# A change to a kernel

A Trainium2 kernel in raw Bass. Each change is traced through the code before it is run; then its result is given, and at the end why.

## The inputs

From the reference program:

~~~python
D_MODEL = 1024
BATCH = 1
SEQ = 256
DEPTH = 1
GRID_W = 64
CTX_LEN = 256
NORM_EPS = 1e-6
N_MOD = 6
NA_HEADS = 16
NA_HEAD_DIM = 64
NA_WIDTH = NA_HEADS * NA_HEAD_DIM
NA_KH = 8
NA_KW = 16
ROPE_BASE = 10000.0
SSD_WIDTH = 2 * D_MODEL
SSD_HEAD_DIM = 64
SSD_HEADS = SSD_WIDTH // SSD_HEAD_DIM
SSD_GROUPS = 4
SSD_STATE = 128
SSD_CONV = 5
SSD_CHUNK = 128
SSD_XBC = SSD_WIDTH + 2 * SSD_GROUPS * SSD_STATE
N_EXPERTS = 16
EXPERT_FF = 2048
EC_CAPACITY_FACTOR = 2
IN_COLS = 3 * NA_WIDTH + SSD_WIDTH + SSD_XBC + 2 * SSD_HEADS + 2 * D_MODEL
DEPTH_2 = 2
HEAD_DIM = 64
A_HEADS = 4
A_VDIM = 2 * HEAD_DIM
B_HEADS = 8
B_BRANCHES = ((128, 1), (512, 4), (2048, 16))
B_BLOCK = 128
C_HEADS = 16
C_Q_RANK = 384
C_KV_RANK = 256
C_NOPE = 64
C_ROPE = 32
C_VDIM = 64
C_SCALE = (C_NOPE + C_ROPE) ** -0.5
IDX_HEADS = 8
IDX_DIM = 64
IDX_ROPE = 32
TOPK_MAX = 256
Q_BLOCK = 128
D_FF = 4 * D_MODEL
PLE_DIM = 256
ROPE_THETA = 10000.0
EPS = 1e-6
N_EVEN = (DEPTH_2 + 1) // 2
F32 = jnp.float32
def setup_inputs(seed=0):
    out = dict(first_inputs(seed))
    for name, value in second_inputs(seed + 1).items():
        if name != "x":
            out[name + "_2"] = value
    return out
def setup_inputs(seed=0):
    import zlib
    import numpy as np
    out = dict(_drawn_inputs(seed))
    spreads = {}
    factors = {'norm_post_ffn': 3.268,
     'na_rpb': 7.136,
     'ssd_d_skip': 4.442,
     'g_cq_2': 2.743,
     'g_ckv_2': 5.435}
    for name, (base, spread) in spreads.items():
        noise = np.random.default_rng([zlib.crc32(name.encode()), seed]).standard_normal(out[name].shape)
        drawn = base * np.exp(spread * noise) if base else spread * noise
        out[name] = jnp.asarray(drawn.astype(out[name].dtype))
    for name, factor in factors.items():
        out[name] = (out[name] * factor).astype(out[name].dtype)
    return out
~~~

## The kernel

This version passes the check below. Parts that the changes do not touch are left out, as marked.

~~~python
from contextlib import ExitStack
import numpy as np
import concourse.bass as bass
from concourse import mybir
F32 = mybir.dt.float32
F32R = mybir.dt.float32r
ALU = mybir.AluOpType
ACT = mybir.ActivationFunctionType
AX = mybir.AxisListType
P = 128
L = 256
TT = L // P
D = 1024
KT = D // P
# ... lines 15 to 24 left out
NE, FF, CAP = 16, 2048, 32
# ... lines 26 to 29 left out
DFF = 4096
# ... lines 31 to 96 left out
def layouts(v):
# ... lines 98 to 138 left out
    for n, kt in (("gate", 2), ("up", 2), ("down", 4)):
# ... lines 140 to 161 left out
def build(nc, d, out):
    es = ExitStack()
    with es:
        def sb(name, shape, dt=F32):
            return es.enter_context(nc.sbuf_tensor(name, shape, dt))
        def sem(name):
            return es.enter_context(nc.semaphore(name))
# ... lines 169 to 174 left out
        def parts_in_work(name, shape, at):
            return nc.alloc_sbuf_tensor_at(name, shape, F32R, offset=work_at + 4 * at)
# ... lines 177 to 197 left out
        bank = [es.enter_context(nc.psum_tensor(f"bank{i}", [P, 512], F32)) for i in range(8)]
# ... lines 199 to 211 left out
            def take(self, *dims):
                n = int(np.prod(dims))
                v = work[:, self.at:self.at + n]
                self.at += n
                assert self.at <= self.end, self.at
                if len(dims) == 1:
                    return v
                names = "abcde"[:len(dims)]
                return v.rearrange(f"p ({' '.join(names)}) -> p {' '.join(names)}", **dict(zip(names, dims)))
        first_in, pcol_in, ctx_in = sem("first_in"), sem("pcol_in"), sem("ctx_in")
        tables_in = sem("tables_in")
        N_TABLES = 5
        x_in = sem("x_in")
        slot_full = [sem(f"slot_full{i}") for i in range(SLOTS)]
        chunk_used = sem("chunk_used")
        stage_end = sem("stage_end")
        gemm_ready, gemm_freed = sem("gemm_ready"), sem("gemm_freed")
        rows_ready = sem("rows_ready")
        dve_step, act_step, pool_step = sem("dve_step"), sem("act_step"), sem("pool_step")
        grow_in, grow_loaded = sem("grow_in"), sem("grow_loaded")
        sT_ready, ada_ready, ada_copied, ada_cols = (sem(n) for n in (
            "sT_ready", "ada_ready", "ada_copied", "ada_cols"))
        eps_pads_ready = sem("eps_pads_ready")
        gdiag_ready, grow_ready = sem("gdiag_ready"), sem("grow_ready")
        sq_done, std_done, xn_done, tr_ready = (sem(n) for n in ("sq_done", "std_done", "xn_done", "tr_ready"))
        post_squared, post_gained, post_std, x_done, norm_std, norm_done, turn_ready, hn_made = (sem(n) for n in (
            "post_squared", "post_gained", "post_std", "x_done", "norm_std", "norm_done", "turn_ready", "hn_made"))
        raw_ready, swap_ready, swap_freed, rope_done = (sem(n) for n in (
            "raw_ready", "swap_ready", "swap_freed", "rope_done"))
        bias_in = [sem(f"bias_in{i}") for i in range(BIASES)]
        att_scores, att_biased, att_exp, att_probs, att_turned, att_copied, att_out, att_stored = (sem(n) for n in (
            "att_scores", "att_biased", "att_exp", "att_probs", "att_turned", "att_copied", "att_out", "att_stored"))
        counts = {}
        def stepper(eng, s):
            def link(ins):
                counts[id(s)] = counts.get(id(s), 0) + 1
                ins.then_inc(s, 1)
                eng.wait_ge(s, counts[id(s)])
            return link
# ... lines 251 to 260 left out
        GROUP, groups = {}, 0
# ... lines 262 to 324 left out
        UPS, DOWNS = DFF // 256, DFF // 512
# ... lines 326 to 328 left out
        pp_ready, pp_taken = sem("pp_ready"), sem("pp_taken")
        def second_layer_chunks(l, w_o):
            rows_chunks(f"o{l}", w_o)
            chunk(f"pp{l}", d["w_ple_proj"][l, 0, 0], 2, D, (pp_ready, 4 * (l + 1)))
            for i in range(UPS):
                chunk(f"up{l}{i}", d["w_mlp_in"][l, 0, i], KT, 256,
                      (gemm_ready, GROUP[f"up{l}"] + 2 * i + 2), True)
# ... lines 336 to 362 left out
        hi_made, lo_made = sem("hi_made"), sem("lo_made")
# ... lines 364 to 367 left out
        def split_upper(act, name):
            c = CHUNK[name]
            act.wait_ge(slot_full[c % SLOTS], slot_count(c))
            act.copy(halves_of(name, ring_parts)[1], halves_of(name, ring)[0]).then_inc(hi_made, 1)
        def split_lower(dve, name):
            lo, hi = halves_of(name, ring_parts)
            dve.wait_ge(hi_made, SPLIT.index(name) + 1)
            dve.tensor_tensor(lo, halves_of(name, ring)[0], hi, ALU.subtract).then_inc(lo_made, 1)
        PIECE = 512
        def split_lower_pool(pool, name):
            lo, hi = halves_of(name, ring_parts)
# ... lines 379 to 381 left out
            for c in range(0, kt * n, PIECE):
                ins = pool.tensor_tensor(lo[:, c:c + PIECE], whole[:, c:c + PIECE], hi[:, c:c + PIECE], ALU.subtract)
# ... lines 384 to 388 left out
        def split_chunk(pe, name):
            _, kt, n, _ = chunks[CHUNK[name]]
            pe.wait_ge(lo_made, SPLIT.index(name) + 1)
            lo, hi = (x.rearrange("p (t n) -> p t n", t=kt) for x in halves_of(name, ring_parts))
            return hi, lo
        def product3(pe, out, a, b, start, stop):
            pe.matmul(out, a[0], b[0], start=start, stop=False)
            pe.matmul(out, a[0], b[1], start=False, stop=False)
            return pe.matmul(out, a[1], b[0], start=False, stop=stop)
# ... lines 398 to 402 left out
        def feat_groups(pe, name, blocks, rows, t0, t1, first, n_groups, ready=None):
            for i in range(n_groups):
# ... lines 405 to 409 left out
                for k in range(KT):
                    if ready is not None and i == 0:
                        ready(pe, k)
                    last = product3(pe, bank[n % 4][:, 0:t1 - t0], [x[:, k, c:c + P] for x in w], [x[:, k, t0:t1] for x in rows],
                                    k == 0, k == KT - 1)
                last.then_inc(gemm_ready, 1)
        def token_groups(pe, name, rows, tiles, first):
            for u in range(2):
                w = split_chunk(pe, f"{name}_{u}")
                for i in range(tiles):
# ... lines 420 to 422 left out
                    for k in range(4):
                        last = product3(pe, bank[n % 4][:, :], [x[:, 4 * u + k, i * P:(i + 1) * P] for x in rows], [x[:, k, :] for x in w],
# ... lines 425 to 453 left out
        def rows_product(pe, name, rows, before_last):
            for t in range(TT):
                for h in range(2):
# ... lines 457 to 461 left out
                    for k in range(KT):
                        last = pe.matmul(bank[4 + 2 * t + h][:, :], rows[:, k, t * P:(t + 1) * P], w[:, k, :], start=k == 0, stop=k == KT - 1)
                    last.then_inc(rows_ready, 1)
        def rows_product3(pe, name, rows, before_last):
            for t in range(TT):
                for h in range(2):
                    for u in range(2):
                        if t == TT - 1 and h == 1 and u == 1:
                            before_last(pe)
                        w = split_chunk(pe, f"{name}{h}{u}")
                        for k in range(4):
                            last = product3(pe, bank[4 + 2 * t + h][:, :], [x[:, 4 * u + k, t * P:(t + 1) * P] for x in rows],
                                            [x[:, k, :] for x in w], u == 0 and k == 0, u == 1 and k == 3)
                    last.then_inc(rows_ready, 1)
        MERGE, EXPERTS, ATTENTION, MLP, PLE, LATENT = range(6)
# ... lines 477 to 486 stand in the diff
                act.wait_ge(ready, n)
                square = act.activation(junk[h], src, ACT.Square, accum_out=small[:, c + h:c + h + 1])
                if squared is None:
                    link(square)
                else:
                    square.then_inc(squared, 1)
# ... lines 493 to 499 left out
        def norm_dve(dve, end, t):
            link = stepper(dve, dve_step)
# ... lines 502 to 531 left out
        def turned_tile(dve, end, t, mul=None, parts=False):
            link = stepper(dve, dve_step)
            for j in range(2):
# ... lines 535 to 544 left out
                link(dve.tensor_tensor(hn_hi[:, 4 * j:4 * j + 4, t * P:(t + 1) * P], src, m, ALU.mult))
                for k in range(4):
                    i = 4 * j + k
                    ins = dve.scalar_tensor_tensor(hn_lo[:, i, t * P:(t + 1) * P], src[:, k, :], mul[:, i:i + 1],
                                                   hn_hi[:, i, t * P:(t + 1) * P], ALU.mult, ALU.subtract)
# ... lines 550 to 571 left out
        def residual(dve, end, tmp, t):
            link = stepper(dve, dve_step)
# ... lines 574 to 577 left out
            for h in range(2):
                x = x_halves[t][h]
                dve.scalar_tensor_tensor(x, tmp[:, 2 * t + h, :], small[:, c:c + 1], x, ALU.mult, ALU.add).then_inc(x_done, 1)
# ... lines 581 to 601 left out
        hT_hi = parts_in_work("hT_hi", [P, KT, 2 * L], 0)
# ... lines 603 to 614 left out
        whole_made, upper_made = sem("whole_made"), sem("upper_made")
        x_taken, ctx_taken, x_made, ctx_made = sem("x_taken"), sem("ctx_taken"), sem("x_made"), sem("ctx_made")
        mul1_ready, first_halves = sem("mul1_ready"), sem("first_halves")
# ... lines 618 to 620 left out
        def first_norm(dve, i, src, xn):
            link = stepper(dve, dve_step)
# ... lines 623 to 635 left out
        def whole_rows(dve, i, k):
            dve.tensor_scalar((x_whole, c_whole)[i][:, k, :], (xT, cT)[i][:, k, :], mul1[:, i, k:k + 1],
                              (mod, modc)[i][:, k:k + 1], ALU.mult, ALU.add).then_inc(whole_made, 1)
        def lower_rows(eng, i, k, made):
            eng.wait_ge(whole_made, KT * i + k + 1)
            eng.wait_ge(upper_made, KT * i + k + 1)
            eng.tensor_tensor(hT_lo[:, k, i * L:(i + 1) * L], (x_whole, c_whole)[i][:, k, :], hT_hi[:, k, i * L:(i + 1) * L],
                              ALU.subtract).then_inc(made, 1)
        def ada_act(act):
# ... lines 645 to 653 left out
            hi, whole = halves_of("q0_0", ring_parts)[1], halves_of("q0_0", ring)[0]
            act.copy(hi[:, 0:1024], whole[:, 0:1024]).then_inc(first_halves, 1)
            act.copy(hi[:, 1024:2048], whole[:, 1024:2048]).then_inc(hi_made, 1)
# ... lines 657 to 665 left out
        def take_ctx(act, g):
            act.wait_ge(tr_ready, 4 + g + 1)
            act.copy(cT[:, 2 * g:2 * g + 2, :], bank[6 + g % 2][:, :].rearrange("p (k l) -> p k l", k=2)).then_inc(ctx_taken, 1)
# ... lines 669 to 673 left out
        def ada_pool(pool):
            lo, hi = halves_of("q0_0", ring_parts)
            whole = halves_of("q0_0", ring)[0]
            pool.wait_ge(hi_made, 1)
            for c in range(1024, 2048, PIECE):
                ins = pool.tensor_tensor(lo[:, c:c + PIECE], whole[:, c:c + PIECE], hi[:, c:c + PIECE], ALU.subtract)
# ... lines 680 to 683 left out
        def ada_set(pe, i, b, row=0):
# ... lines 685 to 687 left out
            for k in range(KT):
                j = k % 4
                last = pe.matmul(b[32 * j:32 * j + 32, :], sT[:, k, left:left + 32], w[:, k, :], start=k < 4 and row == 0, stop=k >= 4,
                                 tile_position=(0, 32 * j), skip_group_check=True)
            return last
        def ada_turn(pe, rows, b, at):
            for i in range(4):
                c = at + 2 * ADA_SET * i
                last = pe.matmul(b[:, c:c + 2 * ADA_SET], rows[:, i * P:(i + 1) * P], pick[:, :], start=True, stop=True)
# ... lines 697 to 714 left out
        def ada_dve(dve):
            link = stepper(dve, dve_step)
# ... lines 717 to 720 left out
            link(dve.tensor_reduce(pick[:, :], p4[:, 0:2 * ADA_SET, :], AX.X, ALU.add))
# ... lines 722 to 728 left out
            lo, hi = halves_of("q0_0", ring_parts)
            dve.wait_ge(first_halves, 1)
            dve.tensor_tensor(lo[:, 0:1024], halves_of("q0_0", ring)[0][:, 0:1024], hi[:, 0:1024], ALU.subtract).then_inc(lo_made, 1)
# ... lines 732 to 734 left out
            link(dve.tensor_tensor(by_block(mod[:, 0:n]), turned_cols(bank[4], 0, 0), by_block(pc("b_ada", 0, n)), ALU.add))
            dve.scalar_tensor_tensor(mul1[:, 0, :], mod[:, 8:16], 1.0, pc("pre_mix", 0, 8), ALU.add, ALU.mult).then_inc(mul1_ready, 1)
# ... lines 737 to 743 left out
            link(dve.tensor_tensor(by_block(modc[:, :]), turned_cols(bank[4], 0, 1), by_block(pc("b_ada", 0, n)), ALU.add))
            dve.scalar_tensor_tensor(mul1[:, 1, :], modc[:, 8:16], 1.0, pc("pre_mix", 0, 8), ALU.add, ALU.mult).then_inc(mul1_ready, 1)
# ... lines 746 to 751 left out
        def ada_rest_dve(dve):
            link = stepper(dve, dve_step)
# ... lines 754 to 756 left out
            for h in range(2):
                link(dve.tensor_tensor(by_block(mod[:, n0 + n * h:n0 + n * h + n]), turned_cols(bank[5], L + 2 * n * h, 0),
                                       by_block(pc("b_ada", n0 + n * h, n)), ALU.add))
            link(dve.scalar_tensor_tensor(mul2[:, :], mod[:, 32:40], 1.0, pc("pre_ffn", 0, 8), ALU.add, ALU.mult))
# ... lines 761 to 764 left out
            link(dve.tensor_reduce(router_sum, moved.rearrange("p k e -> p e k"), AX.X, ALU.add))
# ... lines 766 to 776 left out
        def grow_out(copy, eng, i):
            for h in range(2):
                eng.wait_ge(grow_ready, 2 * i + h + 1)
                copy(grow[:, 512 * h:512 * h + 512], bank[4 + h][:, :]).then_inc(grow_in, 1)
# ... lines 781 to 791 left out
        def rope_act(act, group, extra=None):
# ... lines 793 to 797 left out
            if extra is not None:
                dst, src = extra
                link = stepper(act, act_step)
                link(act.copy(dst, src))
            act.copy(raw[:, n % 2, :], gemm_bank(group)[:, 0:L]).then_inc(gemm_freed, 1)
# ... lines 803 to 809 left out
        def roped_groups(pe, name, rows, t1, swap, between, ready=None, extra={}):
            n = GROUP[name]
            for b in range(4):
                feat_groups(pe, name, b, rows, 0, t1, n + b, 1, ready if b == 0 else None)
# ... lines 814 to 819 left out
        def rope_dve(dve, cos, sin, outs):
            link = stepper(dve, dve_step)
# ... lines 822 to 829 left out
            for i, (dst, p0, p1) in enumerate(outs):
                ins = dve.tensor_tensor(dst, rp[p0:p1, 0, :], rp[p0:p1, 1, :], ALU.add)
# ... lines 832 to 878 left out
        def att_dve(dve, A, after, lam_of=None, between={}):
            link = stepper(dve, dve_step)
            n = A.units * A.parts
            def bias(i):
# ... lines 883 to 887 left out
                dve.tensor_tensor_reduce(out=A.s(i)[:, 0:w], in0=A.score_bank(i)[:, 0:w], in1=A.bias(u), scale=-A.scale, scalar=3e38,
                                         op0=ALU.add, op1=ALU.min, accum_out=stat[:, LEAST, i % SOFT:i % SOFT + 1]).then_inc(att_biased, 1)
            def probs(i):
# ... lines 891 to 898 left out
                else:
                    dve.scalar_tensor_tensor(pr, e, share, lam_of[1][:, 0:w], ALU.mult, ALU.add).then_inc(att_probs, 1)
# ... lines 901 to 919 left out
        def att_act(act, A, turned_free, between={}):
            n = A.units * A.parts
            for step in range(n + TURN):
# ... lines 923 to 932 left out
                if 0 <= i < n and i % A.parts == A.parts - 1:
# ... lines 934 to 937 left out
                    act.copy(A.turned(u), A.turned_bank(u)[:, 0:k * P].rearrange("p (k q) -> p k q", q=P)).then_inc(att_copied, 1)
# ... lines 939 to 1002 left out
        def first_queries(pe):
            x = [t[:, :, 0:L] for t in hT]
            def add(w, b, k, i, first=False, last=False):
                return pe.matmul(bank[b][:, 0:L], w[:, k, b % 2 * P:b % 2 * P + P], x[i][:, k, :], start=first, stop=last,
                                 skip_group_check=True)
            def parts(name):
                lo, hi = (v.rearrange("p (t n) -> p t n", t=KT) for v in halves_of(name, ring_parts))
                return hi, lo
            hi, lo = parts("q0_0")
            pe.wait_ge(hi_made, SPLIT.index("q0_0") + 1)
            for k in range(KT):
                pe.wait_ge(upper_made, k + 1)
                for b in (0, 1):
                    add(hi, b, k, 0, first=k == 0)
            pe.wait_ge(lo_made, SPLIT.index("q0_0") + 1)
            for k in range(KT):
                if k == KT // 2:
                    pe.wait_ge(first_halves, 2)
                for b in (0, 1):
                    add(lo, b, k, 0)
            for k in range(KT):
                pe.wait_ge(x_made, k + 1)
                for b in (0, 1):
                    last = add(hi, b, k, 1, last=k == KT - 1)
                    if k == KT - 1:
                        last.then_inc(gemm_ready, 1)
            hi, lo = parts("q0_1")
# ... lines 1030 to 1083 left out
        def first_half_act(act):
# ... lines 1085 to 1103 left out
            act.copy(ada_more[:, 0, :], bank[7][:, :]).then_inc(ada_copied, 1)
# ... lines 1105 to 1107 left out
        def take_values(act, hf):
            for i in range(4):
                g = GROUP[f"v{hf}"] + i
                act.wait_ge(gemm_ready, g + 1)
                act.copy(v_na[:, i, :], bank[g % 4][:, :]).then_inc(gemm_freed, 1)
# ... lines 1113 to 1174 left out
        def second_rest_act(act):
# ... lines 1176 to 1180 left out
            act.copy(ada_more[:, 1, :], bank[5][:, :]).then_inc(ada_copied, 1)
# ... lines 1182 to 1286 left out
        (dt_rest, dt_table, dt_ready, acs_at_ready, acs_done, dt_made, at_done, ctxw_done,
         sums_out) = (sem(n) for n in (
            "dt_rest", "dt_table", "dt_ready", "acs_at_ready", "acs_done", "dt_made", "at_done",
            "ctxw_done", "sums_out"))
        (pad_zero, conv_done, conv_silu, xt_ready, xt_done, xw_done, h0_ready, h0_done, yoff_ready, yoff_done, cb_ready,
         cb_done, seg_lowered, seg_exp, seg_done, y_ready, y_gated, y_sq, y_tot, y_std, y_norm) = (sem(n) for n in (
# ... lines 1293 to 1295 left out
        abc_in = [sem(f"abc_in{i}") for i in range(2)]
# ... lines 1297 to 1307 left out
        merged = sem("merged")
        o_gates_y_rounded, o_y_made = sem("o_gates_y_rounded"), sem("o_y_made")
# ... lines 1310 to 1314 left out
        row_turned, row_turned_act = sem("row_turned"), sem("row_turned_act")
# ... lines 1316 to 1327 left out
        def dt_rows_act(act):
            act.wait_ge(dt_made, 1)
            act.copy(dtT, bank[5][0:2 * SSD_HEADS, 0:2 * L]).then_inc(dt_table, 1)
# ... lines 1331 to 1370 left out
        def dt_exponents_dve(dve):
# ... lines 1372 to 1374 left out
            dve.tensor_tensor(dt_x, ps, heads[:, 64:128].unsqueeze(1).broadcast_to([P, 4, 64]), ALU.add).then_inc(gemm_freed, 1)
            dve.wait_ge(gemm_freed, n + 1)
            dve.scalar_tensor_tensor(dt_na, dt_x, -1.0, dt_x, ALU.mult, ALU.min).then_inc(dt_rest, 1)
        def dt_quotients_dve(dve):
            link = stepper(dve, dve_step)
            dve.wait_ge(dt_table, 3)
            dve.tensor_scalar(dt_u, dt_e, 1.0, None, ALU.add).then_inc(dt_rest, 1)
# ... lines 1382 to 1424 left out
        def pair_product(pe, g, blk):
# ... lines 1426 to 1430 left out
            for t in range(TT):
                pe.matmul(o[:, t * P:(t + 1) * P], yoff[:, t, blk * P:(blk + 1) * P], ident, start=t == 0, stop=False,
                          skip_group_check=True)
# ... lines 1434 to 1532 left out
        def ssd_act(act):
# ... lines 1534 to 1556 left out
            def take_block(g, b):
# ... lines 1558 to 1564 left out
                act.copy(cin[:, m % 2, 0:s, 2:L + 2], gemm_bank(n)[:, 0:s * L].rearrange("p (s l) -> p s l", s=s)).then_inc(gemm_freed, 1)
# ... lines 1566 to 1578 left out
            def take_b_rows(g):
                act.wait_ge(xt_ready, 5 * g + 5)
                act.wait_ge(xt_done, 5 * g + 4)
                act.copy(bst, bank[6][:, 0:2 * P].rearrange("p (t n) -> p t n", t=TT)).then_inc(xt_done, 1)
            def take_states(g):
                for dr in range(2):
                    act.wait_ge(h0_ready, 2 * g + dr + 1)
                    act.copy(h0[:, dr, :], bank[6 + dr][:, :]).then_inc(h0_done, 1)
# ... lines 1587 to 1598 left out
            def take_gate(i):
                n = GROUP["gates"] + i
                act.wait_ge(gemm_ready, n + 1)
                act.copy(gT[:, i, :], bank[n % 4][:, 0:L]).then_inc(gemm_freed, 1)
# ... lines 1603 to 1682 left out
            act.copy(oT_hi[:, :, :], oT).then_inc(o_gates_y_rounded, 1)
            for i in range(13, GATES):
                take_gate(i)
        def ssd_dve(dve):
            link = stepper(dve, dve_step)
# ... lines 1688 to 1691 left out
            def convolve(g, b):
# ... lines 1693 to 1698 left out
                link(dve.tensor_scalar(c, x[:, :, 0:L], pc("conv_w", m * CONV), pc("conv_b", m), ALU.mult, ALU.add))
                for k in range(1, CONV):
                    ins = dve.scalar_tensor_tensor(c, x[:, :, k:k + L], pc("conv_w", m * CONV + k), c, ALU.mult, ALU.add)
# ... lines 1702 to 1755 left out
            def add_carried(g):
                for dr in range(2):
                    for t in range(TT):
# ... lines 1759 to 1761 left out
                        ins = dve.tensor_tensor(yoff[:, t, :], yoff[:, t, :], yo2, ALU.add)
# ... lines 1763 to 1817 left out
            dve.tensor_tensor(oT_lo[:, :, :], oT, oT_hi[:, :, :], ALU.subtract).then_inc(o_y_made, 1)
# ... lines 1819 to 1834 left out
        def merge_pe(pe):
# ... lines 1836 to 1840 left out
            for u in range(4):
                for k in range(2):
                    w = split_chunk(pe, f"ssd_{u}{k}")
                    for b in range(2):
# ... lines 1845 to 1847 left out
                        for kk in range(KT):
                            last = product3(pe, bank[n % 4][:, 0:L], [x[:, kk, b * P:(b + 1) * P] for x in w],
# ... lines 1850 to 1859 left out
        def merge_act(act):
# ... lines 1861 to 1863 left out
            for i in range(2):
                h = slice(8 * i, 8 * i + 8)
                act.wait_ge(y_norm, 8 * i + 8)
                act.copy(yT_hi[:, h, :], yT[:, h, :]).then_inc(o_gates_y_rounded, 1)
# ... lines 1868 to 1878 left out
        def turned_row_act(act, t, j):
            act.wait_ge(turn_ready, 4 * MERGE + 2 * t + j + 1)
            act.copy(hn[:, 4 * j:4 * j + 4, t * P:(t + 1) * P], bank[2 * t + j][:, :].rearrange("p (k q) -> p k q", k=4)).then_inc(row_turned_act, 1)
        def merge_dve(dve):
            link = stepper(dve, dve_step)
# ... lines 1884 to 1886 left out
            for i in range(2):
                h = slice(8 * i, 8 * i + 8)
                dve.wait_ge(o_gates_y_rounded, i + 3)
                dve.tensor_tensor(yT_lo[:, h, :], yT[:, h, :], yT_hi[:, h, :], ALU.subtract).then_inc(o_y_made, 1)
# ... lines 1891 to 1899 left out
            for i in range(8):
# ... lines 1901 to 1904 left out
                link(dve.tensor_tensor(uT[:, i, :], uT[:, i, :], ut[:, i % 2, :], ALU.add))
                link(dve.tensor_copy(uT_hi[:, i, :], uT[:, i, :]))
                dve.tensor_tensor(uT_lo[:, i, :], uT[:, i, :], uT_hi[:, i, :], ALU.subtract).then_inc(merged, 1)
# ... lines 1908 to 1923 left out
        MORE_AT, MORE = AFTER_N, 2
        pick5 = parts_in_work("pick5", [P, TT, NE, CAP], 0)
# ... lines 1926 to 1939 left out
        xn_hi, xn_lo = parts_in_work("xn_hi", [P, TT, D], r5.at), parts_in_work("xn_lo", [P, TT, D], KT * L)
# ... lines 1941 to 1946 left out
        (logits_ready, aff_max, aff_exp, aff_done, aff_code_turned, place_pick_ready, gather_ready, gather_read,
         pgt_ready, pgt_done, pgate_done, pg_zeroed, xn_rounded, xn_split) = (sem(n) for n in (
             "logits_ready", "aff_max", "aff_exp", "aff_done", "aff_code_turned", "place_pick_ready",
             "gather_ready", "gather_read", "pgt_ready", "pgt_done", "pgate_done", "pg_zeroed", "xn_rounded", "xn_split"))
        (expert_used, gate_ready, up_ready, down_ready, xg_staged, pg_staged, gate_acted, hid_done, hid_turned, hid_copied,
         yo_done, scattered) = (sem(n) for n in (
# ... lines 1953 to 1958 left out
        def round_rows(act, t):
            act.wait_ge(norm_done, 4 * NORMED.index(MERGE) + 2 * t + 2)
            act.copy(xn_hi[:, t, :], xnm[:, t, :]).then_inc(xn_rounded, 1)
        def route_act(act):
# ... lines 1963 to 1966 left out
            grow_out(act.copy, act, 1)
        def turned_gates_act(act):
            for g in range(8):
                act.wait_ge(pgt_ready, g + 1)
                act.copy(PgT.rearrange("p e l -> p (e l)")[:, 512 * g:512 * g + 512], bank[2 + g % 2][:, :]).then_inc(pgt_done, 1)
        def route_pe(pe):
# ... lines 1973 to 1981 left out
            for j in (2, 3, 0, 1):
                if j == 0:
                    pe.wait_ge(grow_in, 4)
                pe.matmul(bank[4 + j][:, :], pg[:, 0, 0, 0:P], pg[:, 0].rearrange("p h l -> p (h l)"), start=True, stop=False, skip_group_check=True)
# ... lines 1986 to 2004 left out
        def gathered(dve, half):
            for k in range(KT):
                dve.wait_ge(gather_ready, KT * half + k + 1)
                dve.tensor_scalar(xgT[:, k, HALF * CAP * half:HALF * CAP * (half + 1)], bank[2 + k % 2][:, 0:HALF * CAP],
                                  mul2[:, k:k + 1], mod[:, 24 + k:25 + k], ALU.mult, ALU.add).then_inc(gather_read, 1)
# ... lines 2010 to 2031 left out
        def route_dve(dve):
            link = stepper(dve, dve_step)
# ... lines 2034 to 2041 left out
            def lower_rows(t):
                dve.wait_ge(xn_rounded, t + 1)
                dve.wait_ge(turn_ready, 4 * MERGE + 2 * t + 2)
                dve.tensor_tensor(xn_lo[:, t, :], xnm[:, t, :], xn_hi[:, t, :], ALU.subtract).then_inc(xn_split, 1)
# ... lines 2046 to 2062 left out
            link(dve.tensor_tensor_scan(place[0:NE, 2, :], place[0:NE, 1, :], place[0:NE, 0, :], 0.0, ALU.mult, ALU.add))
# ... lines 2064 to 2076 left out
        more_full = [sem(f"more_full{i}") for i in range(MORE)]
# ... lines 2078 to 2095 left out
        def expert_pe(pe, e, e2):
            first = type(e) is int and e == 0
            rows = xgT[:, :, 0:CAP] if first else xg[:, e2]
            if not first:
                pe.wait_ge(xg_staged, e + 1)
            for which, ready in ((0, gate_ready), (1, up_ready)):
# ... lines 2102 to 2105 left out
                for c in range(4):
# ... lines 2107 to 2111 left out
                    for k2 in range(2):
                        for n in range(4):
                            last = pe.matmul(bank[which][32 * n:32 * n + 32, :], rows[:, 2 * c + k2, :],
# ... lines 2115 to 2144 left out
            for t in range(TT):
                for half in range(2):
                    pe.matmul(bank[4 + 2 * t + half][:, :], pg[:, e2, half, t * P:(t + 1) * P], yo[:, e2, :],
                              start=False, stop=False, skip_group_check=True).then_inc(scattered, 1)
# ... lines 2149 to 2154 left out
        def expert_act(act, e, e2):
# ... lines 2156 to 2160 left out
            act.copy(hidT[:, e2, :], bank[2][:, :]).then_inc(hid_copied, 1)
            act.wait_ge(down_ready, e + 1)
            act.copy(yo[:, e2, :], bank[3][:, :]).then_inc(yo_done, 1)
# ... lines 2164 to 2192 left out
        def expert_dve_first(dve, e):
# ... lines 2194 to 2198 left out
                dve.tensor_scalar(xg[:, e], xgT[:, :, e * CAP:(e + 1) * CAP], 1.0, None, ALU.mult).then_inc(xg_staged, 1)
            dve.wait_ge(pgt_done, 1)
            for half in range(2):
                p0 = 64 * half
                dve.tensor_scalar(pg[p0:p0 + 64, e, half, :], PgT[p0:p0 + 64, e, :], 1.0, None, ALU.mult).then_inc(pg_staged, 1)
            dve.wait_ge(gate_acted, e + 2)
# ... lines 2205 to 2216 stand in the diff
        gterm = rm.take(2, 512)
        PLE_AT = WORK - 2 * L - TT * D - 512
        rm = Region(PLE_AT)
        ppl = rm.take(TT, D)
        pT = work[:, WORK - 2 * L:WORK].rearrange("p (k l) -> p k l", k=2)
        def ple_bank(i):
# ... lines 2223 to 2233 left out
                    pe.wait_ge(pp_taken, 4 * l + i - 1)
                for k in range(2):
                    last = pe.matmul(ple_bank(i)[:, :], pT[:, k, t * P:(t + 1) * P], w[:, k, 512 * h:512 * h + 512], start=k == 0, stop=k == 1)
                last.then_inc(pp_ready, 1)
        def take_ple(act, l, i):
            t, h = i // 2, i % 2
# ... lines 2240 to 2246 stand in the diff
                    n = GROUP[f"up{l}"] + 2 * i + b
                    pe.wait_ge(gemm_freed, n - 3)
                    if 2 * i + b in (0, 3):
                        pe.wait_ge(pp_taken, 4 * l + (3 if i == 0 else 4))
# ... lines 2251 to 2258 stand in the diff
                w = split_chunk(pe, f"dn{l}{i}{h}")
                for k in range(4):
                    last = product3(pe, bank[4 + 2 * t + h][:, :], [x[:, 4 * i + k, t * P:(t + 1) * P] for x in hid], [x[:, k, :] for x in w],
# ... lines 2262 to 2273 stand in the diff
                        turn_tile(pe, MLP + 3 * l, 0)
                    last = part(DOWNS - 2, h, t)
                    if t == 1:
                        last.then_inc(chunk_used, 1)
                    part(DOWNS - 1, h, t).then_inc(rows_ready, 1)
        def units_of(l):
            return [f"up{l}{i}" for i in range(UPS)] + [f"dn{l}{i}{h}" for i, h in DOWN_ORDER]
        SPLIT_EARLY = 2
        def mlp_act(act, l):
# ... lines 2283 to 2298 stand in the diff
            round_hid(2 * UPS - 1)
            for u in units[UPS + SPLIT_EARLY + 1:]:
                split_upper(act, u)
            close_act(act, MLP + 3 * l, rows_ready, [ROWS[f"dn{l}"] + j + 1 for j in range(4)], tmpm)
        def mlp_dve(dve, l):
            units = units_of(l)
# ... lines 2305 to 2320 stand in the diff
                split_lower(dve, u)
            dve.wait_ge(grow_loaded, 16 * (2 * l + 2))
            close_dve(dve, MLP + 3 * l, tmpm)
        def split_early_pool(pool, l):
            for u in units_of(l)[:SPLIT_EARLY]:
                split_lower_pool(pool, u)
        def load_grow(pool, i):
# ... lines 2328 to 2346 left out
        def ple_act(act, l):
            n = GROUP[f"ple{l}"]
            act.wait_ge(gemm_freed, n)
            for t in range(TT):
                for h in range(2):
                    act.wait_ge(gemm_ready, n + 2 * t + h + 1)
                    act.activation(gs[:, t, 512 * h:512 * h + 512], bank[(n + 2 * t + h) % 4][:, :], ACT.Sigmoid).then_inc(gemm_freed, 1)
# ... lines 2354 to 2373 stand in the diff
            pool.dma_start(pT, d["pT"][l].rearrange("(k p) n -> p k n", p=P)).then_inc(pT_in, 16)
        r6 = Region(AFTER_N + KT * L, ROPE0)
        q_ab = {t: r6.take(4, L) for t in "ab"}
        k_ab = {t: r6.take(4, L) for t in "ab"}
        v_ab = {t: r6.take(TT, 512) for t in "ab"}
        s_ab, pr_ab = r6.take(SOFT, L), r6.take(AHEAD, L)
        PT_a, PT_b = r6.take(2, TT, P), r6.take(3, TT, L)
# ... lines 2381 to 2384 left out
        lam_sub_sum, lam_sub_root, av_ready, av_stored, sub_done, sub_ready, sub_out = (sem(n) for n in (
# ... lines 2386 to 2393 left out
        def ab_proj_pe(pe):
            for t in "ab":
                for m in "qk":
                    roped_groups(pe, t + m, (hn_hi, hn_lo), L, "swap32", lambda: None, halves_turned(EXPERTS) if t + m == "aq" else None)
                token_groups(pe, t + "v", (hn_hi, hn_lo), TT, GROUP[t + "v"])
# ... lines 2399 to 2401 left out
        def ab_proj_act(act):
            split_upper(act, "ak_0")
            for t in "ab":
# ... lines 2405 to 2409 left out
                for i in range(TT):
                    n = GROUP[t + "v"] + i
                    act.wait_ge(gemm_ready, n + 1)
                    act.copy(v_ab[t][:, i, :], bank[n % 4][:, :]).then_inc(gemm_freed, 1)
# ... lines 2414 to 2417 left out
        def ab_proj_dve(dve):
            link = stepper(dve, dve_step)
# ... lines 2420 to 2434 left out
            for i in range(2):
                dve.tensor_tensor_reduce(out=oA[:, i, 0:HD], in0=hv[:, 2 * i, :], in1=hv[:, 2 * i + 1, :], scale=1.0, scalar=0.0,
                                         op0=ALU.mult, op1=ALU.add, accum_out=lam[:, i:i + 1]).then_inc(lam_sub_sum, 1)
            dve.wait_ge(lam_sub_root, 1)
            link(dve.tensor_tensor(lam[:, 4:5], lam[:, 2:3], lam[:, 3:4], ALU.subtract))
            link(dve.tensor_scalar(lam[:, 5:6], lam[:, 4:5], -1.0, -LAM_INIT, ALU.mult, ALU.add))
# ... lines 2441 to 2490 left out
        def ab_att_dve(dve):
            link = stepper(dve, dve_step)
# ... lines 2493 to 2499 left out
            dve.tensor_reduce(sub[:, 0, :], oA2, AX.X, ALU.add).then_inc(lam_sub_sum, 1)
# ... lines 2501 to 2514 left out
        r9 = Region(AFTER_N)
# ... lines 2516 to 2536 left out
        q_rotated, sel_done = sem("q_rotated"), sem("sel_done")
        (c_std, c_norm, c_rot, ct_ready, ct_out, ix_ready, ix_relu, ix_added) = (sem(n) for n in (
# ... lines 2539 to 2601 left out
        def c_act(act):
            link = stepper(act, act_step)
# ... lines 2604 to 2610 left out
            for i, (c, t) in enumerate(((1, 0), (0, 0), (0, 1), (1, 1))):
# ... lines 2612 to 2614 left out
                act.copy(cct[:, t, 512 * c:512 * c + w], bank[n % 4][:, 0:w]).then_inc(gemm_freed, 1)
# ... lines 2616 to 2621 left out
            for b in range(C_HEADS // 2):
                n = GROUP["uk"] + b
                act.wait_ge(gemm_ready, n + 1)
                link(act.copy(k_c[0:64, 2 * b, :], bank[n % 4][0:64, 0:L]))
                act.copy(k_c[64:128, 2 * b + 1, :], bank[n % 4][64:128, 0:L]).then_inc(gemm_freed, 1)
            for n in range(2 * IDX_HEADS):
# ... lines 2628 to 2631 left out
                act.activation(relu[:, n % 2, 0:w], bank[4 + n % 2][:, 0:w], ACT.Relu).then_inc(ix_relu, 1)
            for i in range(4):
# ... lines 2634 to 2636 left out
                act.copy(v_c[:, t, 512 * h:512 * h + 512], bank[n % 4][:, :]).then_inc(gemm_freed, 1)
            for h in range(C_HEADS):
                n = GROUP["uq"] + h
                act.wait_ge(gemm_ready, n + 1)
                act.copy(q_c[:, h, :], bank[n % 4][:, 0:L]).then_inc(gemm_freed, 1)
# ... lines 2642 to 2649 left out
        def c_dve(dve):
            link = stepper(dve, dve_step)
# ... lines 2652 to 2668 left out
            def rotate_keys(t):
# ... lines 2670 to 2676 left out
                link(dve.tensor_tensor(rot[:, 0, t, :], rot[:, 0, t, :], rot[:, 1, t, :], ALU.add))
# ... lines 2678 to 2709 left out
            for qt in range(TT):
                w = causal_w(qt)
                a, m = acc[:, qt, 0:w], mask_of(0, qt)
                for h in range(IDX_HEADS):
                    n = IDX_HEADS * qt + h
                    dve.wait_ge(ix_relu, n + 1)
                    dve.scalar_tensor_tensor(a, relu[:, n % 2, 0:w], wi[:, qt, h:h + 1], m if h == 0 else a, ALU.mult, ALU.add).then_inc(ix_added, 1)
                    dve.wait_ge(ix_added, n + 1)
            for qt in range(TT):
# ... lines 2719 to 2724 left out
                link(dve.tensor_tensor(bsel[:, qt, 0:w], a, m, ALU.add))
# ... lines 2726 to 2729 left out
        out_in = sem("out_in")
# ... lines 2731 to 2895 left out
~~~

## The check

Each version is built for the chip and then run in the instruction-level simulator with its race detector on. The run must end, and the outputs must be finite and agree with the reference within bounds. A version can fail by a data race, a semaphore race, a deadlock, NaN or inf, wrong values, a read of memory that it has not written, or a refusal by the build. The simulator fills memory that was never written with NaN and refuses most reads of bytes that still belong to an earlier tile.

## Change 1, to the kernel above

~~~diff
--- before.py
+++ after.py
@@ -477,10 +477,10 @@
         POSTED, NORMED = [0, 1, 2, 3, 5, 6], [0, 1, 2, 4, 5]
         x_halves = [[xres[:, t, 512 * h:512 * h + 512] for h in range(2)] for t in range(TT)]
         hn = work[:, 0:KT * L].rearrange("p (k l) -> p k l", k=KT)
-        hn_hi = parts_in_work("hn_hi", [P, KT, L], 0)
         xnm = work[:, KT * L:KT * L + TT * D].rearrange("p (t n) -> p t n", t=TT)
         AFTER_N = KT * L + TT * D
-        hn_lo = parts_in_work("hn_lo", [P, KT, L], AFTER_N)
+        hn_parts = parts_in_work("hn_parts", [P, 2, AFTER_N // L, L], 0)
+        hn_hi, hn_lo = (hn_parts[:, i, 0:KT, :] for i in range(2))
         def root_of_rows(act, halves, junk, c, done, squared=None, first=0):
             link = stepper(act, act_step)
             for h, (ready, n, src) in enumerate(halves):
@@ -2205,12 +2205,13 @@
             dve.wait_ge(up_ready, e + 1)
             dve.tensor_tensor(hid[:, e, :], bank[1][:, :], sg[:, e, :], ALU.mult).then_inc(hid_done, 1)
         tab_in, pT_in = sem("tab_in"), sem("pT_in")
-        hid_relu, hid_squared, hid_rounded = sem("hid_relu"), sem("hid_squared"), sem("hid_rounded")
+        hid_crossed, hid_squared, hid_rounded, hid_made = sem("hid_crossed"), sem("hid_squared"), sem("hid_rounded"), sem("hid_made")
         HID = AFTER_N + KT * L
         hid_hi = parts_in_work("hid_hi", [P, DFF // P, L], HID)
         hid_lo = parts_in_work("hid_lo", [P, DFF // P, L], HID + DFF // P * L)
         rm = Region(HID + 2 * DFF // P * L)
-        hid_r = rm.take(2, L)
+        HID_BUFS = 4
+        hid_s = rm.take(HID_BUFS, L)
         tmpm = xnm.rearrange("p t (h n) -> p (t h) n", h=2)
         rm = Region(AFTER_N)
         gs = rm.take(TT, D)
@@ -2240,7 +2241,6 @@
             act.wait_ge(pp_ready, 4 * l + i + 1)
             act.copy(ppl[:, t, 512 * h:512 * h + 512], ple_bank(i)[:, :]).then_inc(pp_taken, 1)
         def mlp_pe(pe, l):
-            rows = hn_hi, hn_lo
             for i in range(UPS):
                 w = split_chunk(pe, f"up{l}{i}")
                 for b in range(2):
@@ -2251,8 +2251,10 @@
                     for k in range(KT):
                         if i == 0 and b == 0 and k % 4 == 0:
                             wait_turned(pe, (ATTENTION, LATENT)[l], 3 + k // 4)
-                        last = product3(pe, bank[n % 4][:, 0:L], [x[:, k, b * P:(b + 1) * P] for x in w], [x[:, k, :] for x in rows],
-                                        k == 0, k == KT - 1)
+                        hi, lo = (x[:, k, b * P:(b + 1) * P] for x in w)
+                        pe.matmul(bank[n % 4][:, :].rearrange("p (i l) -> p i l", i=2), hi, hn_parts[:, :, k, :],
+                                  start=k == 0, stop=False, skip_group_check=True)
+                        last = pe.matmul(bank[n % 4][:, 0:L], lo, hn_hi[:, k, :], start=False, stop=k == KT - 1, skip_group_check=True)
                     last.then_inc(gemm_ready, 1)
             hid = hid_hi, hid_lo
             def part(i, h, t):
@@ -2262,12 +2264,12 @@
                                     i == 0 and k == 0, i == DOWNS - 1 and k == 3)
                 return last
             for i in range(DOWNS - 2):
-                pe.wait_ge(gemm_freed, GROUP[f"up{l}"] + 4 * i + 4)
+                pe.wait_ge(hid_made, 2 * UPS * l + 4 * i + 4)
                 for h in range(2):
                     for t in range(TT):
                         last = part(i, h, t)
                     last.then_inc(chunk_used, 1)
-            pe.wait_ge(gemm_freed, GROUP[f"up{l}"] + 2 * UPS)
+            pe.wait_ge(hid_made, 2 * UPS * (l + 1))
             for t in range(TT):
                 for h in range(2):
                     if t == 1 and h == 1:
@@ -2283,16 +2285,15 @@
             units = units_of(l)
             split_upper(act, units[SPLIT_EARLY])
             def round_hid(m):
-                n = GROUP[f"up{l}"] + m
-                act.wait_ge(hid_squared, 32 * l + m + 1)
-                act.copy(hid_hi[:, m, :], bank[n % 4][:, 0:L]).then_inc(hid_rounded, 1)
+                act.wait_ge(hid_squared, 2 * UPS * l + m + 1)
+                act.copy(hid_hi[:, m, :], hid_s[:, m % HID_BUFS, :]).then_inc(hid_rounded, 1)
             for i in range(UPS):
                 for m in (2 * i, 2 * i + 1):
                     n = GROUP[f"up{l}"] + m
                     act.wait_ge(gemm_ready, n + 1)
-                    if m >= 2:
-                        act.wait_ge(hid_squared, 32 * l + m - 1)
-                    act.activation(hid_r[:, m % 2, :], bank[n % 4][:, 0:L], ACT.Relu).then_inc(hid_relu, 1)
+                    if m >= HID_BUFS:
+                        act.wait_ge(hid_made, 2 * UPS * l + m - HID_BUFS + 1)
+                    act.copy(hid_s[:, m % HID_BUFS, :], bank[n % 4][:, L:2 * L]).then_inc(hid_crossed, 1)
                     if m >= 1:
                         round_hid(m - 1)
                 split_upper(act, units[i + SPLIT_EARLY + 1])
@@ -2305,16 +2306,18 @@
             dve.wait_ge(lo_made, SPLIT.index(units[SPLIT_EARLY]))
             split_lower(dve, units[SPLIT_EARLY])
             def lower_hid(m):
-                n = GROUP[f"up{l}"] + m
-                dve.wait_ge(hid_rounded, 32 * l + m + 1)
-                dve.tensor_tensor(hid_lo[:, m, :], bank[n % 4][:, 0:L], hid_hi[:, m, :], ALU.subtract).then_inc(gemm_freed, 1)
+                dve.wait_ge(hid_rounded, 2 * UPS * l + m + 1)
+                dve.tensor_tensor(hid_lo[:, m, :], hid_s[:, m % HID_BUFS, :], hid_hi[:, m, :], ALU.subtract).then_inc(hid_made, 1)
             for i in range(UPS):
                 for m in (2 * i, 2 * i + 1):
-                    b = bank[(GROUP[f"up{l}"] + m) % 4][:, 0:L]
-                    dve.wait_ge(hid_relu, 32 * l + m + 1)
-                    dve.tensor_tensor(b, b, hid_r[:, m % 2, :], ALU.mult).then_inc(hid_squared, 1)
+                    n = GROUP[f"up{l}"] + m
+                    s = hid_s[:, m % HID_BUFS, :]
+                    dve.wait_ge(hid_crossed, 2 * UPS * l + m + 1)
+                    dve.tensor_tensor(s, s, bank[n % 4][:, 0:L], ALU.add).then_inc(gemm_freed, 1)
                     if m >= 1:
                         lower_hid(m - 1)
+                    dve.wait_ge(gemm_freed, n + 1)
+                    dve.scalar_tensor_tensor(s, s, 0.0, s, ALU.max, ALU.mult).then_inc(hid_squared, 1)
                 split_lower(dve, units[i + SPLIT_EARLY + 1])
             lower_hid(2 * UPS - 1)
             for u in units[UPS + SPLIT_EARLY + 1:]:
@@ -2354,20 +2357,19 @@
                 if l == 0:
                     norm_act(act, PLE, t)
         def ple_dve(dve, l):
+            link = stepper(dve, dve_step)
             for t in range(TT):
                 for h in range(2):
                     n = GROUP[f"ple{l}"] + 2 * t + h
                     dve.wait_ge(gemm_freed, n + 1)
                     dve.wait_ge(pp_taken, 4 * l + 4)
-                    dve.tensor_tensor(gterm[:, h, :], ppl[:, t, 512 * h:512 * h + 512], gs[:, t, 512 * h:512 * h + 512], ALU.mult).then_inc(gate_put, 1)
-                    dve.wait_ge(gate_put, 4 * l + 2 * t + h + 1)
+                    link(dve.tensor_tensor(gterm[:, h, :], ppl[:, t, 512 * h:512 * h + 512], gs[:, t, 512 * h:512 * h + 512], ALU.mult))
                     x = x_halves[t][h]
                     dve.tensor_tensor(x, x, gterm[:, h, :], ALU.add).then_inc(x_done, 1)
                 dve.wait_ge(x_done, 4 * (PLE + 3 * l) + 2 * t + 2)
                 if l == 0:
                     norm_dve(dve, PLE, t)
                     turned_tile(dve, PLE, t, pc("mix_pre2", 8, 8))
-        gate_put = sem("gate_put")
         def ple_pool(pool, l):
             if l:
                 pool.wait_ge(pp_ready, 4 * l)
~~~

### Trace

1. The diff, in order.
   - `hn_hi` and `hn_lo` become slices of one tensor `hn_parts` `[P, 2, AFTER_N // L, L]` at offset 0.
   - `hid_relu` goes, and `hid_crossed` and `hid_made` come. `hid_r` (2 rows) becomes `hid_s` (`HID_BUFS` = 4 rows).
   - `mlp_pe` up groups: one 512-column matmul plus one 256-column matmul per k. The down parts wait on `hid_made`.
   - `mlp_act`: the Relu becomes a copy of `bank[n % 4][:, L:2 * L]`, and rounding reads `hid_s`.
   - `mlp_dve`: an add from the bank into `hid_s`, then the square there. `gemm_freed` moves to the add.
   - `ple_dve`: `gate_put` is replaced by the `dve_step` link.

2. Addresses of `hn_parts`. KT*L = 2048, TT*D = 2048, so AFTER_N = 4096 and AFTER_N // L = 16. Part 0 rows 0..7 are elements 0..2047. Part 1 starts at 16*256 = 4096 and ends at 6143. Both are the old `hn_hi` and `hn_lo` places. The span of 8192 elements covers `xnm` (2048..4095) and the start of `hid_hi` (from 6144), but rows 8..15 are never indexed through it. `work` reaches past 22528, so the span is inside. The writers in `turned_tile` write through the same slices with dtype F32R, so every byte read has its producer.

3. Operands of the new matmul. `hn_parts[:, :, k, :]` is `[P, 2, 256]` with steps 4096 and 1: 512 moving columns, the limit in the Trainium skill's TensorE page. The output is the whole bank, 512 fp32 in one 2 KiB bank. Partitions come from dim 0 alone. `split_chunk` returns `hi, lo`, which is the order unpacked. Legal.

4. Does accumulation survive two widths in one bank? At k = 0 the wide matmul has `start=True`: it clears the bank's bits, overwrites both halves and sets bits on all 512 columns. Then `lo * hn_hi` with `start=False` adds on columns 0..255. At k = 1..7 the wide one adds hi*hi to the lower half and hi*lo to the upper half, and the narrow one adds lo*hi below. The sum of halves is the old `product3`. Only the narrow matmul ever carries `stop`; the Trainium skill's PSUM page says `last_mm` has no observable effect, and `skip_group_check=True` is given on both. The values hold.

5. Readiness. Group 0 waits `wait_turned(..., 3)` at k = 0 and 4 at k = 4. Rows 0..3 of both parts were already consumed after the same waits, as `product3` read `rows` hi and lo at each k. `tmpm`, which lies between the parts, is written by `close_act` only after `rows_ready`, long after the up reads. This closes.

6. Whole-bank ownership. Group n waits `gemm_freed >= n - 3`, so group n-4 is freed. The free is now DVE's add, issued after `dve.wait_ge(hid_crossed, ...m + 1)`, so ACT's read of the upper half has completed as well. The waits on `pp_taken` at m = 0 and 3 still stand ahead of the wider writes. No ACT and DVE reads of one bank overlap: ACT goes on to bank n+1 while DVE reads bank n.

7. `hid_s` trips. m = 0: ACT copies the upper half into slot 0, crossed = 1. DVE adds `bank[:, 0:L]` with one PSUM input, freed = n+1, waits for n+1, then squares, squared = 1. m = 1: ACT copies slot 1, then `round_hid(0)` waits for squared 1. DVE adds, `lower_hid(0)` waits for rounded 1, made = 1, then it squares slot 1. m = 4: ACT waits `hid_made >= 1`, which is `lower_hid(0)` done, so slot 0 is free. m = 17: wait 14 covers `lower_hid(13)`, slot 1. m = 31: wait 28 covers m = 27, slot 3. Then `round_hid(31)` and `lower_hid(31)` bring made to 32. For l = 1 the base is 32.

8. Can these loops lock? ACT at m needs made m-3, produced in DVE's trip m-3, which needs `round_hid(m-4)`, issued in ACT's trip m-3. DVE trip m needs crossed m+1 and rounded m, and rounded m needs squared m from DVE trip m-1. Each requirement points backwards. The splits keep their place after the second m of each i, upper on ACT before lower on DVE. No cycle shows.

9. Same-engine visibility on DVE. The Trainium skill's VectorE page warns that the pipeline flush does not make a read after write safe. Add then square goes through `gemm_freed >= n + 1`; square then `lower_hid` goes through squared and rounded. Could another engine's increment satisfy `n + 1`? Every earlier group frees once, later up groups are freed by DVE itself, and the ple frees on ACT wait for `gemm_freed >= n` and for ple products that need the closed MLP rows. So n+1 is only reached after the add.

10. Function. `(s max 0.0) * s` is s squared for positive s and zero otherwise, equal to relu squared. Input and output are one access pattern, element by element. `hid_hi` is then F32R of that, and `hid_lo` the difference.

11. Down parts. For i, wait made 4i+4, and blocks 4i..4i+3 of hi and lo are complete; i = 5 waits 24. The final wait is 32(l+1), which follows all adds too, so `turn_tile` for MLP finds its banks read.

12. `ple_dve`. The link waits on `dve_step`, which only DVE counts. The next overwrite of `gterm[:, h]` follows the `x_done` wait. Semaphore total: `hid_relu` and `gate_put` out, `hid_crossed` and `hid_made` in, so no growth. Any other user of `gate_put` would be in omitted lines.

13. Space. `hid_s` is elements 22528..23551, formerly to 23039. `ppl` starts at WORK - 3072; WORK and ROPE0 are in omitted lines, so the extra 2 KiB per partition against them cannot be settled here.

14. Weighing. The riskiest new access is DVE's in-place add and square of `hid_s` with the bank freed early, closed by `dve.wait_ge(gemm_freed, n + 1)` and the `hid_crossed` wait. Nothing printed fails; the residue is the extra 512 elements of `hid_s` beside unseen neighbours. The forecast is a pass.

Verdict before the run: it passes the check (chance of passing: 80 in 100).

### Result

The version passed the check. It also gave the right result on a Trainium2 chip.

## Why change 1 passed

A near version read memory that it had not written, or went out of bounds:

~~~text
RuntimeError: Attempt to read data for sbuf tensor hn_parts_64 (id: 41) accessed memory that's potentially conflicting with
  - hn_hi_51 (line 176, 
~~~

From that version to this one:

~~~diff
--- before.py
+++ after.py
@@ -478,8 +478,8 @@
         x_halves = [[xres[:, t, 512 * h:512 * h + 512] for h in range(2)] for t in range(TT)]
         hn = work[:, 0:KT * L].rearrange("p (k l) -> p k l", k=KT)
-        hn_hi = parts_in_work("hn_hi", [P, KT, L], 0)
         xnm = work[:, KT * L:KT * L + TT * D].rearrange("p (t n) -> p t n", t=TT)
         AFTER_N = KT * L + TT * D
-        hn_lo = parts_in_work("hn_lo", [P, KT, L], AFTER_N)
+        hn_parts = parts_in_work("hn_parts", [P, 2, AFTER_N // L, L], 0)
+        hn_hi, hn_lo = (hn_parts[:, i, 0:KT, :] for i in range(2))
         def root_of_rows(act, halves, junk, c, done, squared=None, first=0):
             link = stepper(act, act_step)
@@ -2213,5 +2213,4 @@
         HID_BUFS = 4
         hid_s = rm.take(HID_BUFS, L)
-        hn_parts = parts_in_work("hn_parts", [P, 2, AFTER_N // L, L], 0)
         tmpm = xnm.rearrange("p t (h n) -> p (t h) n", h=2)
         rm = Region(AFTER_N)
~~~

The wide matmul reads `hn_parts[:, :, k, :]`, so one operand spans bytes that were formerly two tensors, `hn_hi` and `hn_lo`. Those bytes are written through the slices in `turned_tile`. What lets the simulator accept the read is `hn_hi, hn_lo = (hn_parts[:, i, 0:KT, :] for i in range(2))`: writers and the matmul use one tensor. Part 1 starts at element 16 * 256 = 4096, which is AFTER_N, so the addresses did not move.

In the near version `hn_hi` and `hn_lo` were separate tensors and `hn_parts` was a third name over the same bytes. Its message refuses a read of `hn_parts_64` as potentially conflicting with `hn_hi_51`; the rest of the list is cut off. The reader is likely this matmul, since it is the only printed read through `hn_parts`. The message says only that the read touches memory potentially conflicting with another tensor. The rule inferred from it and from the diff is that the simulator refuses most reads, under one tensor's name, of bytes last written under another.

The arithmetic holds by the code and the Trainium skill's PSUM page. The first wide matmul clears the bank's bits and sets all 512 columns. Later wide matmuls add to both halves, and `lo * hn_hi` adds to columns 0 to 255. The output is exactly one 2 KiB bank. The version also gave the right result on a chip; the near version on a chip is not run.

The trace in hindsight. The forecast was right. Step 2 decided it: it found that the writers in `turned_tile` go through slices of the same tensor and that 4096 and 6143 bound part 1. It did not say what a second name over those bytes would cause, which is the fault of the near version. Step 4 settled the two matmul widths. Step 13 left open whether 512 more elements of `hid_s` fit beside unseen neighbours; the build and the pass settle that for this version. Step 5 rested on the left-out body of `close_act`, and step 12 left other users of `gate_put` open; the build found none missing.

To carry over. When a raw-address alias is added so that one operand can span two existing buffers, check that the writers of those bytes go through that same tensor; equal addresses alone do not satisfy the simulator.
